# A change to a kernel

A Trainium2 kernel in raw Bass. Each change is traced through the code before it is run; then its result is given, and at the end why.

## The inputs

From the reference program:

~~~python
D_MODEL = 1024
BATCH = 1
SEQ = 256
DEPTH = 1
A_HEADS = 8
A_HEAD_DIM = 64
A_WIDTH = A_HEADS * A_HEAD_DIM
MOBA_BLOCK = 256
MOBA_TOPK = 3
MOBA_Q_CHUNK = 32
B_HEADS = 8
B_NOPE = 64
B_ROPE = 32
B_V = 64
B_WIDTH = B_HEADS * B_V
Q_LORA = 256
KV_LORA = 128
MLA_Q_BLOCK = 128
PEER_HEADS = 8
PEER_NKEYS = 128
PEER_EXPERTS = PEER_NKEYS * PEER_NKEYS
PEER_HALF = 128
PEER_QDIM = 2 * PEER_HALF
PEER_TOPK = 16
PEER_TOKEN_CHUNK = 128
ROPE_THETA = 10000.0
RMS_EPS = 1e-6
IN_WIDTHS = (A_WIDTH, A_WIDTH, A_WIDTH, Q_LORA, KV_LORA, B_ROPE, D_MODEL, D_MODEL)
IN_TOTAL = 3 * A_WIDTH + Q_LORA + KV_LORA + B_ROPE + 2 * D_MODEL
DEPTH_2 = 2
PLE_DIM = 256
N_EVEN = (DEPTH_2 + 1) // 2
N_ODD = DEPTH_2 // 2
A_WIDTH_2 = D_MODEL // 2
A_GROUPS = 4
A_GROUP_DIM = A_WIDTH_2 // A_GROUPS
A_CHUNK = 128
B_HEADS_2 = 4
B_HEAD_DIM = (D_MODEL // 2) // B_HEADS_2
B_WIDTH_2 = B_HEADS_2 * B_HEAD_DIM
B_CONV = 4
B_CHUNK = 64
C_HEADS = 8
C_HEAD_DIM = D_MODEL // (2 * C_HEADS)
Q_BLOCK = 128
def setup_inputs(seed=0):
    out = dict(first_inputs(seed))
    for name, value in second_inputs(seed + 1).items():
        if name != "x":
            out[name + "_2"] = value
    return out
def setup_inputs(seed=0):
    import zlib
    import numpy as np
    out = dict(_drawn_inputs(seed))
    spreads = {}
    factors = {'mix_norm_g': 7.725,
     'q_norm_g': 8.0,
     'kv_norm_g': 8.0,
     'ffn_norm_g': 26.08,
     'gmlp_v_gain_2': 3.643,
     'gdn_a_log_2': 3.092,
     'attn_q_gain_2': 2.991,
     'attn_k_gain_2': 3.301,
     'diff_lambda_2': 5.582,
     'ln_ple_2': 5.002}
    for name, (base, spread) in spreads.items():
        noise = np.random.default_rng([zlib.crc32(name.encode()), seed]).standard_normal(out[name].shape)
        drawn = base * np.exp(spread * noise) if base else spread * noise
        out[name] = __import__('jax').numpy.asarray(drawn.astype(out[name].dtype))
    for name, factor in factors.items():
        out[name] = (out[name] * factor).astype(out[name].dtype)
    return out
~~~

## The kernel

This version passes the check below. Parts that the changes do not touch are left out, as marked.

~~~python
from contextlib import ExitStack
import math
import numpy as np
import concourse.bass as bass
from concourse import mybir
F32 = mybir.dt.float32
F32R = mybir.dt.float32r
BF16 = mybir.dt.bfloat16
U32 = mybir.dt.uint32
I32 = mybir.dt.int32
ACT = mybir.ActivationFunctionType
ALU = mybir.AluOpType
AX_X = mybir.AxisListType.X
P = 128
SEQ, D = 256, 1024
NT = SEQ // P
KD = D // P
NEG = -1e30
LOWEST = -3.0e38
EPS = 1e-6
A_H, A_DH = 8, 64
B_H, B_NOPE, B_ROPE, B_V = 8, 64, 32, 64
B_DK = B_NOPE + B_ROPE
Q_LORA, KV_LORA = 256, 128
VC_W = 512 + Q_LORA + KV_LORA + B_ROPE
PE_H, NKEYS, TOPK = 8, 128, 16
G_H, G_DK, G_CH = 4, 128, 64
M_G = 4
C_H, C_DH = 8, 64
# ... lines 30 to 33 left out
LAM_INIT = 0.8 - 0.6 * math.exp(-0.3)
RING = 4
# ... lines 36 to 39 left out
R_START, R_QUERY, R_LAST, R_EVEN, R_MLP, R_PLE, R_ODD = 0, 1, 2, 3, (4, 7), (5, 8), 6
# ... lines 41 to 49 left out
R_KG = R_QG + 64
R_SG = R_KG + 64
R_LAM = R_SG + 128
R_ALOG = R_LAM + 256
R_DT = R_ALOG + 4
# ... lines 55 to 60 stand in the diff
        first[name] = len(plan)
        plan.extend((src, "row", k, c0, width) for k in blocks)
    def cols(name, src, blocks):
        first[name] = len(plan)
# ... lines 65 to 78 left out
    rows("v", "expert_v", range(NKEYS), 0, D)
    rows("zba", "w_in_e", range(KD), 2560, 520)
    cols("qkv_e", "w_qkv_e", range(12))
    rows("uv", "w_in_e", range(KD), 0, 1024)
# ... lines 83 to 91 stand in the diff
                plan.append((f"w_mlp1_{layer}", "col", f, 0, D))
            if f:
                plan.append((f"w_mlp2_{layer}", "row", f - 1, 0, D))
        rows(f"ple{layer}", f"w_ple_{layer}", range(PLE // P), 0, D)
        rows(f"gate{layer}", f"w_gate_{layer}", range(KD), 0, D)
# ... lines 97 to 103 stand in the diff
STEPS = SEQ // QUAD
LOOPED = HALF - 4
MLP_SKIP = 3
MLP_ROUNDS = (D_FF // P - 2) // 2
# ... lines 108 to 128 left out
def share(semaphore, signals):
    base, shared = 0, {}
    for name, count in signals:
        shared[name] = (semaphore, base)
        base += count
    return shared
SHARED = {
    **share("acc_read_dve", [("ev_" + g, 2 if g == "kvup" else 4) for g in (
        "qk", "vc", "qup", "kvup", "br_a", "br_b", "wout", "v", "out_e", "mlp0", "ple0",
        "v1", "out_o", "mlp1", "ple1")]),
    **share("raw_qk1", [("raw_q1", 4), ("raw_k1", 4)]),
    **share("acc_read_act", [("ev_ga", 4), ("ev_gb", 4), ("ev_zba", 2), ("ev_uv", 4), ("ev_gate0", 4),
# ... lines 141 to 151 stand in the diff
                          ("kbe", 1), ("o_ss", 2),
                          ("lam_exp", 1), ("qk_root", 2), ("o1_ss", 4)]),
    **share("small_dve", [("angles", 1), ("rope_a", 1), ("cn", 1), ("cT", 3), ("rope_q", 1),
# ... lines 155 to 161 stand in the diff
    **share("small_pe", [("gcT", 2), ("gcrow", 2), ("mix", 2)]),
}
def program(nc, ins, out):
    ctx = ExitStack()
    with ctx:
# ... lines 167 to 170 left out
        def sem(name):
            name = SHARED.get(name, (name, 0))[0]
            if name not in sems:
                sems[name] = ctx.enter_context(nc.semaphore(name))
            return sems[name]
        def upto(name, value):
            return value + SHARED.get(name, (name, 0))[1]
        KB = 1024
        BIG, HT, MISC = 48 * KB, 176 * KB, 192 * KB
        w_raw = at("w_raw", 0, [P, RING, 1024])
        w_hi = at("w_hi", 16 * KB, [P, RING, 1024], F32R)
        w_lo = at("w_lo", 32 * KB, [P, RING, 1024], F32R)
        hT_hi = at("hT_hi", HT, [P, KD, SEQ], F32R)
        hT_lo = at("hT_lo", HT + 8 * KB, [P, KD, SEQ], F32R)
# ... lines 185 to 190 left out
        ident = small("ident", [P, P])
# ... lines 192 to 208 left out
        causal1 = at("causal1", HOT2 + 2 * KB, [P, 3 * P])
# ... lines 210 to 215 left out
        rstd = small("rstd", [P, 2])
# ... lines 217 to 224 left out
        stat = small("stat", [P, 64])
        sq16 = small("sq16", [P, 16])
# ... lines 227 to 230 left out
        mx1 = small("mx1", [P, 16, 2])
        sum1 = small("sum1", [P, 16, 2])
# ... lines 233 to 238 left out
        X = big("X", 120, [P, NT, D])
# ... lines 240 to 242 left out
        VC = big("VC", 8, [P, NT, VC_W])
# ... lines 244 to 249 left out
        QB = big("QB", 48, [P, NT, B_H, B_DK])
# ... lines 251 to 286 left out
        rows = big("rows", 0, [P, R_ALL])
# ... lines 288 to 307 left out
        aT = big("aT", 101, [P, NT, G_H, P])
# ... lines 309 to 330 left out
        Q1 = big("Q1", 9, [P, NT, D])
        K1 = big("K1", 17, [P, NT, D])
        V1 = big("V1", 25, [P, NT, D])
        QKT = big("QKT", 33, [P, 16, SEQ])
        ALIBI = big("ALIBI", 49, [P, C_H, 3 * P])
        S1 = big("S1", 61, [P, 2, 3 * P])
        PR1 = big("PR1", 64, [P, 4, 3 * P])
        PT1 = big("PT1", 70, [P, 2, 3 * P])
        O1 = big("O1", 73, [P, NT, D])
        SQ = big("SQ", 81, [P, NT, D])
# ... lines 341 to 351 left out
        acc = [ctx.enter_context(nc.psum_tensor(f"acc{i}", [P, 512], F32)) for i in range(4)]
        col = [ctx.enter_context(nc.psum_tensor(f"col{i}", [P, 512], F32)) for i in range(2)]
        mb = [ctx.enter_context(nc.psum_tensor(f"mb{i}", [P, 512], F32)) for i in range(2)]
# ... lines 355 to 364 left out
        def have_rstd(eng, which, t=NT - 1):
            eng.wait_ge(sem("rstd"), NT * which + t + 1)
        iota_ps = acc[0][:, 0:P]
        first_ps = acc[0][:, P:P + SEQ]
        index_ps = acc[1]
# ... lines 370 to 375 stand in the diff
        sp_a, sp_e, sp_u, sp_l, sp_low, sp_sum = (mb[1][:, 8 * i:8 * i + 8] for i in range(6))
        block = ctx.enter_context(nc.Block())
        def src_of(j):
            name, kind, b, c0, width = PLAN[j]
# ... lines 380 to 400 left out
        def acc_full(eng, g, bank):
            if bank < 3:
                eng.wait_ge(sem("acc_full"), 3 * GROUPS.index(g) + bank + 1)
            else:
                used(eng, last_of[g])
        def used(eng, j, i=0):
            eng.wait_ge(sem(f"used{j % RING}"), upto(f"used{j % RING}", j // RING + i + 1))
        @block.sync
        def _(sp):
            sp.dma_start(X[:, 0, :], x_dram[:, 0, :]).then_inc(sem("x0_in"), 16)
            sp.dma_start(cols[:, :], ins["cols"]).then_inc(sem("cols_in"), 16)
            def load(j, src=None, i=0):
# ... lines 413 to 421 left out
                sp.dma_start(dst, src_of(j) if src is None else src).then_inc(sem(f"raw{s}"), 16)
            j = 0
            while j < len(PLAN):
# ... lines 425 to 428 left out
                if j == FIRST["query"] + 8:
                    sp.wait_ge(sem("ev_wout"), upto("ev_wout", 4))
                    sp.dma_start(x_spill, X[:, :, :]).then_inc(sem("x_spilled"), 16)
# ... lines 432 to 459 left out
        def _(pe):
            mm = nc.tensor.matmul
            def chunk_in(j, i=0):
                pe.wait_ge(sem(f"hi{j % RING}"), upto(f"hi{j % RING}", j // RING + i + 1))
                pe.wait_ge(sem(f"lo{j % RING}"), upto(f"lo{j % RING}", j // RING + i + 1))
# ... lines 465 to 483 left out
            def row_group(g, freed, hi=None, lo=None, blocks=None, norm=None, before=None,
                          stream=None):
                j0 = FIRST[g]
                hi = hi or (lambda k: lambda t: hT_hi[:, k, t * P:(t + 1) * P])
                lo = lo or (lambda k: lambda t: hT_lo[:, k, t * P:(t + 1) * P])
                count = last_of[g] - j0 + 1
                for k in range(count):
                    b = k if blocks is None else blocks[k]
                    if norm is not None:
                        block_in(norm, k)
                    if stream and b % 2 == 0:
                        pe.wait_ge(sem(stream + "_E"), upto(stream + "_E", b // 2 + 1))
                    if before and k in before[::2]:
                        before[before.index(k) + 1]()
                    row_chunk(j0 + k, 0, hi(b), lo(b), k == 0, k == count - 1, freed)
# ... lines 499 to 528 left out
            def fills(name, banks, n0=0):
                for b, parts in enumerate(banks):
                    if b + n0 >= 2:
                        pe.wait_ge(sem(name + "_E"), upto(name + "_E", b + n0 - 1))
                    for c, src in parts:
                        rows_, n = src.shape[1], src.shape[0]
                        m = pe.transpose(mb[b % 2][0:rows_, c:c + n], src, ident[:, :])
                    m.then_inc(sem(name + "_T"), 1)
            pe.wait_ge(sem("ident"), 2)
# ... lines 538 to 550 left out
                pe.wait_ge(sem("qa_E"), upto("qa_E", 4))
# ... lines 552 to 567 left out
                    pe.wait_ge(sem("masked"), u - 1)
# ... lines 569 to 586 left out
                pe.wait_ge(sem("pT_E"), upto("pT_E", u + 1))
# ... lines 588 to 765 left out
            pe.wait_ge(sem("tok_E"), upto("tok_E", 6))
# ... lines 767 to 789 left out
                    x.then_inc(sem("fT_T"), 1)
            pe.wait_ge(sem("fT_E"), upto("fT_E", 4))
            pe.wait_ge(sem("fT_A"), upto("fT_A", 4))
# ... lines 793 to 834 left out
            pe.wait_ge(sem("oc_E"), upto("oc_E", 2))
# ... lines 836 to 862 left out
            for k in range(KD // 2, KD):
                if k % 2 == 0:
                    pe.wait_ge(sem("oc_E"), upto("oc_E", k // 2 + 1))
# ... lines 866 to 900 left out
                row_group(f"gate{layer}", f"ev_ple{layer}", norm=turn)
            raw_T(T_MLP[0], "ev_out_e")
            mlp(0, "ev_out_e")
            gated_projection(0)
# ... lines 905 to 917 stand in the diff
                h, r = w // 2, slice(C_DH * (w % 2), C_DH * (w % 2) + C_DH)
                q, k = QKT[r, h, :], QKT[r, C_H + h, :]
                mm(col[w % 2][:, 0:P], q[:, 0:P], k[:, 0:P], start=True, stop=True)
# ... lines 921 to 946 stand in the diff
        @block.scalar
        def _(act):
            f = nc.scalar.activation
            counts = {}
            def then(ins, name):
                counts[name] = counts.get(name, 0) + 1
                ins.then_inc(sem(name), 1)
                act.wait_ge(sem(name), upto(name, counts[name]))
            def split(j, i=0):
                s = j % RING
                act.wait_ge(sem(f"raw{s}"), upto(f"raw{s}", (j // RING + 1 + i) * 16))
# ... lines 958 to 960 left out
                f(w_hi[:, s, 0:w], w_raw[:, s, 0:w], ACT.Copy).then_inc(sem(f"hi{s}"), 1)
            done = [0]
            def split_to(j):
                while done[0] < min(j, len(PLAN)):
                    split(done[0])
                    done[0] += 1
            def row_squares(name, rows_):
                for t in rows_:
                    for h in range(2):
                        act.wait_ge(sem(name), upto(name, 2 * t + h + 1))
                        c = slice(h * 512, (h + 1) * 512)
                        f(junk[:, t, c], X[:, t, c], ACT.Square, scale=D ** -0.5,
                          accum_out=ss[:, t, h:h + 1]).then_inc(sem("ss"), 1)
            def turned(turn, dst=hT_hi, first=None):
                for k in range(KD):
                    if k % 2 == 0:
                        act.wait_ge(sem("xnT"), 4 * turn + k // 2 + 1)
                    f(dst[:, k, :], banks_of(turn)[k // 2][:, (k % 2) * SEQ:(k % 2 + 1) * SEQ],
                      ACT.Copy, scale=gain_of(turn, k)).then_inc(sem("hT_hi"), 1)
                    if first and k == 1:
                        first()
            def evacuate(g, dst, func, ev, which):
                have_rstd(act, which)
                for t in range(NT):
                    for n in range(2):
                        acc_full(act, g, 2 * t + n)
                        o = dst(t, n)
                        f(o, acc[2 * t + n][:, 0:o.shape[1]], func,
                          scale=rstd[:, t:t + 1]).then_inc(sem(ev), 1)
            halves = lambda m: lambda t, n: m[:, t, n * 512:(n + 1) * 512]
            def stream_hi(name, fills=range(4)):
                for b in fills:
                    act.wait_ge(sem(name + "_T"), upto(name + "_T", b + 1))
                    f(hT_hi[:, 2 * b:2 * b + 2, :].rearrange("p k s -> p (k s)"), mb[b % 2][:, :],
                      ACT.Copy).then_inc(sem(name + "_H"), 1)
            act.wait_ge(sem("eps"), 1)
            nc.scalar.dma_start(X[:, 1, :], x_dram[:, 1, :]).then_inc(sem("x1_in"), 16)
# ... lines 998 to 1000 left out
            for t in range(NT):
                act.wait_ge(sem("x1_in" if t else "x0_in"), 16)
                for h in range(2):
                    c = slice(h * 512, (h + 1) * 512)
                    f(junk[:, t, c], X[:, t, c], ACT.Square, scale=D ** -0.5,
                      accum_out=ss[:, t, h:h + 1]).then_inc(sem("ss"), 1)
# ... lines 1007 to 1011 left out
            for t in range(NT):
                then(f(junk[:, 0, 0:Q_LORA], VC[:, t, 512:512 + Q_LORA], ACT.Square,
                       accum_out=stat[:, t:t + 1]), "css")
                then(f(junk[:, 0, 0:KV_LORA], VC[:, t, 768:768 + KV_LORA], ACT.Square,
                       accum_out=stat[:, 2 + t:3 + t]), "css")
# ... lines 1017 to 1024 left out
                  ACT.Copy).then_inc(sem("qa_E"), 1)
# ... lines 1026 to 1028 left out
            def copy_probs(u, dst, full, free, n, signal):
                act.wait_ge(sem(full), upto(full, n + 1))
                if n >= 2:
                    act.wait_ge(sem(free), upto(free, n - 1))
                f(dst[:, n % 2, :], mb[n % 2][:, 0:3 * P], ACT.Copy).then_inc(sem(signal), 1)
# ... lines 1034 to 1043 left out
                act.wait_ge(sem("masked"), u + 1)
# ... lines 1045 to 1178 left out
            act.wait_ge(sem("tok_E"), upto("tok_E", 4))
# ... lines 1180 to 1223 left out
                act.wait_ge(sem("fT_T"), upto("fT_T", n + 1))
                f(fT[:, n % 4, n // 4, :, :].rearrange("p h d -> p (h d)"), mb[1][:, :],
                  ACT.Copy).then_inc(sem("fT_A"), 1)
# ... lines 1227 to 1240 left out
            for t in range(NT):
                split_to(FIRST["out_e"] + (6 if t == 0 else KD))
                act.wait_ge(sem("o_E"), 2 * t + 2)
                for h in range(G_H):
                    x = f(decA[:, t, h, :], Ot[:, t, h, :], ACT.Square, scale=G_DK ** -0.5,
                          accum_out=stat[:, 4 * t + h:4 * t + h + 1])
# ... lines 1247 to 1250 left out
            def mlp(layer):
                j0 = FIRST[f"mlp{layer}"]
                f0 = layer * D_FF // P
                def relu2(blk, j, i, s):
# ... lines 1255 to 1257 left out
                    f(H_r[:, s, :], col[s][:, 0:SEQ], ACT.Relu).then_inc(sem("relu"), 1)
                    act.wait_ge(sem("relu"), blk + 1 + f0)
                    f(H_q[:, s, :], H_r[:, s, :], ACT.Square).then_inc(sem("square"), 1)
# ... lines 1261 to 1291 left out
            def head_squares(g):
                for t in range(NT):
                    for n in range(2):
                        act.wait_ge(sem("raw_" + g), upto("raw_" + g, 2 * t + n + 1))
                        f(SQ[:, t, n * 512:(n + 1) * 512], acc[2 * t + n][:, :], ACT.Square,
                          scale=rstd[:, t:t + 1]).then_inc(sem("ev_" + g), 1)
            for m, nxt in enumerate(("k1", "v1")):
                split_to(FIRST[nxt] + 3)
                have_rstd(act, R_ODD)
# ... lines 1301 to 1338 stand in the diff
            mlp(1)
            gated_projection(1)
            split_to(len(PLAN))
        @block.gpsimd
        def _(pool):
            g = nc.gpsimd
            counts = {}
            def then(ins, name):
                counts[name] = counts.get(name, 0) + 1
                ins.then_inc(sem(name), 1)
                pool.wait_ge(sem(name), upto(name, counts[name]))
            g.memset(epsc[:, :], EPS).then_inc(sem("eps"), 1)
# ... lines 1351 to 1362 left out
            def rest(j, i=0):
                s = j % RING
                pool.wait_ge(sem(f"hi{s}"), upto(f"hi{s}", j // RING + 1 + i))
# ... lines 1366 to 1368 left out
                g.tensor_tensor(w_lo[:, s, 0:w], w_raw[:, s, 0:w], w_hi[:, s, 0:w].bitcast(F32),
                                ALU.subtract).then_inc(sem(f"lo{s}"), 1)
# ... lines 1371 to 1413 left out
                        sem("rstd"), 1)
# ... lines 1415 to 1423 left out
                pool.wait_ge(sem("tok_E"), upto("tok_E", 6))
# ... lines 1425 to 1456 left out
            while j < len(PLAN):
                if j in norm_at:
                    row_rstd()
                if j == FIRST["zba"] + 3:
                    have_rstd(pool, R_LAST)
                    g.tensor_scalar(r12, rstd[:, :], 1.0, None, ALU.mult).then_inc(sem("r1_kept"), 1)
                if j == FIRST["zba"] + 5:
# ... lines 1464 to 1466 left out
                    g.tensor_tensor(r12, r12, rstd[:, :], ALU.mult).then_inc(sem("r12"), 1)
                for layer in range(2):
                    if j == FIRST[f"ple{layer}"]:
                        row_rstd()
                        have_rstd(pool, R_MLP[layer])
                        g.tensor_tensor(rsq, rstd[:, :], rstd[:, :], ALU.mult).then_inc(
# ... lines 1473 to 1483 left out
                if j == FIRST["out_e"]:
                    pool.wait_ge(sem("l2_ss"), upto("l2_ss", 1))
                    then(g.tensor_scalar(sq16[:, :], sq16[:, :], EPS, None, ALU.add), "pool")
                    g.tensor_tensor(sq16[:, :], sq16[:, :], minus_half[:, :], ALU.pow).then_inc(
# ... lines 1488 to 1500 stand in the diff
                    r = stat[:, 4 * t:4 * t + 4]
                    pool.wait_ge(sem("o_ss"), upto("o_ss", t + 1))
                    then(g.tensor_scalar(r, r, EPS, None, ALU.add), "pool")
                    g.tensor_tensor(r, r, minus_half[:, 0:4], ALU.pow).then_inc(sem("o_r"), 1)
# ... lines 1505 to 1507 left out
        def _(dve):
            v = nc.vector
            counts = {}
            def then(ins, name="dve"):
                counts[name] = counts.get(name, 0) + 1
                ins.then_inc(sem(name), 1)
                dve.wait_ge(sem(name), upto(name, counts[name]))
            def go(ins, name="dve"):
                counts[name] = counts.get(name, 0) + 1
                ins.then_inc(sem(name), 1)
# ... lines 1518 to 1526 left out
            def turned(turn, hi=hT_hi, lo=hT_lo, first=None):
                for k in range(KD):
                    if k % 2 == 0:
                        dve.wait_ge(sem("hT_hi"), KD * turn + k + 2)
                    v.scalar_tensor_tensor(
# ... lines 1532 to 1534 left out
                        op0=ALU.mult, op1=ALU.subtract).then_inc(sem("hT"), 1)
                    if first and k == 1:
                        first()
            def stream_T(name, fills=range(4)):
                for b in fills:
                    dve.wait_ge(sem(name + "_H"), upto(name + "_H", b + 1))
                    k = slice(2 * b, 2 * b + 2)
                    v.tensor_tensor(hT_lo[:, k, :].rearrange("p k s -> p (k s)"), mb[b % 2][:, :],
                                    hT_hi[:, k, :].bitcast(F32).rearrange("p k s -> p (k s)"),
                                    ALU.subtract).then_inc(sem(name + "_E"), 1)
# ... lines 1545 to 1549 left out
            def evac(g, dst, which=None):
                if which is not None:
                    have_rstd(dve, which)
                for t, n, a in banks(g):
                    o = dst(t, n)
                    if which is None:
                        i = v.tensor_copy(o, a[:, 0:o.shape[1]])
                    else:
                        i = v.tensor_scalar(o, a[:, 0:o.shape[1]], rstd[:, t:t + 1], None, ALU.mult)
                    (then if (t, n) == (1, 1) else go)(i, "ev_" + g)
            def half(m):
                return lambda t, n: m[:, t, n * 512:(n + 1) * 512]
            def residual(g, old=X):
                for t, n, a in banks(g):
                    c = slice(n * 512, (n + 1) * 512)
                    if g.startswith("mlp"):
                        x = v.scalar_tensor_tensor(out=X[:, t, c], in0=a[:, :], scalar=rsq[:, t:t + 1],
                                                   in1=old[:, t, c], op0=ALU.mult, op1=ALU.add)
                    else:
                        x = v.tensor_tensor(X[:, t, c], a[:, :], old[:, t, c], ALU.add)
                    x.then_inc(sem("ev_" + g), 1)
            def copies(name, fill_dst):
                for b, dst in enumerate(fill_dst):
                    dve.wait_ge(sem(name + "_T"), upto(name + "_T", b + 1))
                    then(v.tensor_copy(dst, mb[b % 2][0:dst.shape[0], 0:dst.shape[1]]), name + "_E")
# ... lines 1575 to 1628 left out
            def masked(dst, src, mask, top, scale, name):
                for t, (a, b) in enumerate(((0, P), (P, 3 * P))):
                    i = v.tensor_tensor_reduce(dst[:, a:b], src[:, a:b], mask[:, a:b], 1.0, LOWEST,
                                               ALU.add, ALU.max, top[:, t:t + 1])
                    if t == 0:
                        go(i)
                then(i)
                then(v.tensor_scalar(top, top, -scale, None, ALU.mult), name)
# ... lines 1637 to 1776 left out
            dve.wait_ge(sem("pk_T"), upto("pk_T", 1))
            then(v.tensor_copy(gT[:, :], mb[0][:, 0:SEQ]))
            then(v.tensor_copy(i1T[:, :], mb[0][:, SEQ:2 * SEQ]), "pk_E")
            dve.wait_ge(sem("pk_T"), upto("pk_T", 2))
# ... lines 1781 to 1923 left out
                dve.wait_ge(sem("fT_T"), upto("fT_T", n + 1))
# ... lines 1925 to 2023 left out
            def mlp(layer):
                j0 = FIRST[f"mlp{layer}"]
                f0 = layer * D_FF // P
                def squares(blk, s):
# ... lines 2028 to 2030 left out
                    v.tensor_tensor(H_lo[:, s, :], H_q[:, s, :], H_hi[:, s, :].bitcast(F32),
                                    ALU.subtract).then_inc(sem("H"), 1)
# ... lines 2033 to 2042 left out
            def gated_projection(layer):
                turned(T_PLE[layer])
                evac(f"ple{layer}", half(G2))
                for b in range(5):
# ... lines 2047 to 2050 left out
                    if b:
                        dve.wait_ge(sem("dve"), counts["dve"] - (b < 4))
                        t, c = (b - 1) // 2, slice(((b - 1) % 2) * 512, ((b - 1) % 2 + 1) * 512)
                        v.tensor_tensor(X[:, t, c], acc[b - 1][:, :], X[:, t, c], ALU.add).then_inc(
                            sem(f"x_ple{layer}"), 1)
            turned(T_MLP[0])
            mlp(0)
            gated_projection(0)
            turned(T_ODD)
            dve.wait_ge(sem("causal"), 6)
# ... lines 2061 to 2068 stand in the diff
                then(v.tensor_tensor_reduce(SQ[:, 0, 0:64], lam[0], lam[1], 1.0, 0.0, ALU.mult,
                                            ALU.add, stat[:, n:n + 1]), "lam_dots")
            assert R_KG == R_QG + C_DH
            dve.wait_ge(sem("hT"), KD * (T_ODD + 1))
            then(v.tensor_copy(head_gain, rows[:, R_QG:R_QG + 2 * C_DH]))
            have_rstd(dve, R_ODD)
            for m, (g, src) in enumerate((("q1", Q1), ("k1", K1))):
# ... lines 2076 to 2078 left out
                x = src[:, :, :].rearrange("p t (n d) -> p (t n) d", d=C_DH)
                y = SQ[:, :, :].rearrange("p t (n d) -> p (t n) d", d=C_DH)
                dve.wait_ge(sem("ev_" + g), upto("ev_" + g, 4))
                then(v.tensor_reduce(sq32[:, :], y, AX_X, ALU.add), "qk_ss")
# ... lines 2083 to 2145 stand in the diff
def kernel(**inputs):
    import concourse.bacc as bacc
    from concourse.bass_utils import run_bass_kernel_spmd
    a = {k: np.ascontiguousarray(x) for k, x in inputs.items()}
# ... lines 2150 to 2199 left out
    ins = {k: nc.dram_tensor(f"in_{k}", x.shape, mybir.dt.from_np(x.dtype),
# ... lines 2201 to 2205 left out
~~~

## The check

Each version is built for the chip and then run in the instruction-level simulator with its race detector on. The run must end, and the outputs must be finite and agree with the reference within bounds. A version can fail by a data race, a semaphore race, a deadlock, NaN or inf, wrong values, a read of memory that it has not written, or a refusal by the build. The simulator fills memory that was never written with NaN and refuses most reads of bytes that still belong to an earlier tile. The race detector takes semaphore waits and drains, with what follows from them, as order. Queue order serves between TensorE's matmuls and transposes, except in the row-tile case below; on another engine it does not order a compute instruction's write after an earlier compute instruction's read, whatever the distance. It also counts as data races, when nothing orders them, two engines on one PSUM bank and 32-partition quadrant, reads included; two matmuls from different row tiles of one tiling mode into one bank and quadrant; and two Pool instructions in which different Q7 cores both read or both write the same 16 partitions, the cores being counted from each operand's start partition. A wait on an engine's compute instruction covers its earlier compute instructions. Most reads of SBUF or PSUM bytes last written under another tensor's name are refused, padding included.

## Change 1, to the kernel above

~~~diff
--- before.py
+++ after.py
@@ -55,6 +55,7 @@
 R_ALL = R_DT + 4
 N_FREQ = A_DH // 2 + B_ROPE // 2
 ROWS_OVER = -(-R_ALL // SEQ)
+OUT_ORDER = [(0, 0), (0, 1), (1, 0), (1, 1), (0, 2), (1, 2), (0, 3), (1, 3)]
 def chunk_plan():
     plan, first = [], {}
     def rows(name, src, blocks, c0, width):
@@ -83,9 +84,13 @@
     rows("out_e", "w_out_e", range(KD), 0, D)
     for layer in range(2):
         if layer:
-            for n, name in enumerate(("q1", "k1", "v1")):
+            for n, name in enumerate(("q1", "k1")):
                 rows(name, "w_qkv_o", range(KD), n * D, D)
-            rows("out_o", "w_out_o", range(KD), 0, D)
+            first["v1"] = len(plan)
+            plan.extend(("w_qkv_o", "pair", b, 2 * D + 512 * n, D) for n in range(2)
+                        for b in range(KD // 2))
+            first["out_o"] = len(plan)
+            plan.extend(("w_out_o", "pair", b, 512 * n, D) for n, b in OUT_ORDER)
         first[f"mlp{layer}"] = len(plan)
         for f in range(D_FF // P + 1):
             if f < D_FF // P:
@@ -97,7 +102,7 @@
     return plan, first
 PLAN, FIRST = chunk_plan()
 GROUPS = ["qk", "vc", "ga", "qup", "kvup", "br_a", "br_b", "wout", "v", "zba", "uv", "out_e",
-          "mlp0", "ple0", "gate0", "q1", "k1", "v1", "out_o", "mlp1", "ple1", "gate1"]
+          "mlp0", "ple0", "gate0", "q1", "k1", "mlp1", "ple1", "gate1"]
 U0, V0 = FIRST["u"], FIRST["v"]
 HALF = NKEYS // 2
 QUAD = 4
@@ -141,11 +146,11 @@
                              ("ev_q1", 4), ("ev_k1", 4), ("ev_gate1", 4)]),
     **share("x_gated", [("x_ple0", 4), ("x_ple1", 4)]),
     **share("filled", [("qa_T", 4), ("c_T", 2), ("pT", 16), ("y_T", 2), ("m_T", 4),
-                       ("pk_T", 2), ("tok_T", 6), ("fT_T", 8), ("oc_T", 4), ("qk1_T", 8), ("aT", 8),
-                       ("o1_T", 4)]),
+                       ("pk_T", 2), ("tok_T", 6), ("fT_T", 8), ("oc_T", 4), ("qm_T", 4), ("km_T", 4),
+                       ("aT", 8)]),
     **share("fill_read_dve", [("qb_E", 8), ("yA_E", 2), ("y_E", 2), ("m_E", 4), ("pk_E", 2),
-                              ("tok_E", 6), ("fT_E", 4), ("oc_E", 4), ("qk1_E", 8), ("o1_E", 4)]),
-    **share("fill_read_act", [("qa_E", 4), ("pT_E", 16), ("fT_A", 4), ("aT_E", 8)]),
+                              ("tok_E", 6), ("fT_E", 4), ("oc_E", 4), ("km_E", 4), ("o1_E", 4)]),
+    **share("fill_read_act", [("qa_E", 4), ("pT_E", 16), ("fT_A", 4), ("qm_E", 4)]),
     **share("stream_hi", [("yA_H", 2), ("y_H", 2), ("m_H", 4), ("oc_H", 4), ("o1_H", 4)]),
     **share("small_act", [("trig", 1), ("crms", 2), ("best_exp", 1), ("alog", 1), ("sp_exp", 1), ("beta", 1),
                           ("sp_ln", 1), ("l2_ss", 1), ("egc", 1), ("v_ss", 1), ("qd", 1),
@@ -155,7 +160,7 @@
                           ("rope_k", 1), ("rope_b", 2), ("y", 4), ("best", 1), ("picks", 1),
                           ("x_final", 4), ("sp", 2), ("g_ready", 1), ("k_map", 1),
                           ("q_map", 1), ("kb_map", 1), ("kd_factor", 1), ("y0", 1), ("oc", 2), ("lam_dots", 2),
-                          ("o1", 2)]),
+                          ("o1", 4)]),
     **share("small_pool", [("l2_r", 1), ("v_mean", 1), ("vb", 1), ("v_r", 1), ("gv", 1), ("kd", 1),
                            ("dec_q", 1), ("zg", 1), ("o_r", 2),
                            ("o1_r", 4)]),
@@ -370,6 +375,7 @@
         is_ps = acc[1]
         gelu_ps = [acc[2], acc[3]]
         ba = stat[:, 0:16].rearrange("p (t n) -> p t n", t=NT)
+        inv1 = stat[:, 8:40].rearrange("p (w t) -> p w t", t=NT)
         head_r = col[0][:, 0:32]
         head_gain = col[1][:, 0:2 * C_DH]
         sp_x, sp_d, sp_r = stat[:, 40:48], sq32[:, 0:8], sq32[:, 16:24]
@@ -905,13 +911,33 @@
             raw_T(T_ODD, "x_ple0")
             row_group("q1", "x_ple0", norm=T_ODD)
             row_group("k1", "ev_q1")
-            row_group("v1", "ev_k1")
-            pe.wait_ge(sem("qk1"), 2)
-            fills("qk1", [[(kk * SEQ + t * P, (Q1 if b < 4 else K1)[:, t, (2 * (b % 4) + kk) * P:
-                                                                 (2 * (b % 4) + kk + 1) * P])
-                           for kk in range(2) for t in range(NT)] for b in range(8)])
-            pe.wait_ge(sem("qk1_E"), upto("qk1_E", 8))
-            pe.wait_ge(sem("ev_v1"), upto("ev_v1", 4))
+            def values_w(n, k):
+                j, kk = FIRST["v1"] + 4 * n + k // 2, k % 2
+                s = j % RING
+                if kk == 0:
+                    chunk_in(j)
+                w = slice(kk * 512, kk * 512 + 512)
+                for t in range(NT):
+                    o, rows_ = acc[2 * n + t], slice(t * P, (t + 1) * P)
+                    if k == 0:
+                        pe.wait_ge(sem("ev_k1"), upto("ev_k1", 2 * n + t + 1))
+                    mm(o[:, :], hT_hi[:, k, rows_], w_hi[:, s, w], start=k == 0, stop=False)
+                    mm(o[:, :], hT_hi[:, k, rows_], w_lo[:, s, w], start=False, stop=False)
+                    m = mm(o[:, :], hT_lo[:, k, rows_], w_hi[:, s, w], start=False, stop=k == KD - 1)
+                    if k == KD - 1 and t == 0:
+                        m.then_inc(sem("v1_full"), 1)
+                if kk:
+                    m.then_inc(sem(f"used{s}"), 1)
+            def head_maps(src):
+                return [[(kk * SEQ + t * P, src[:, t, (2 * b + kk) * P:(2 * b + kk + 1) * P])
+                         for kk in range(2) for t in range(NT)] for b in range(4)]
+            for k in range(KD):
+                if k == 4:
+                    pe.wait_ge(sem("qk1"), 1)
+                    fills("qm", head_maps(Q1))
+                values_w(0, k)
+            values_w(1, 0)
+            values_w(1, 1)
             def scores1(w):
                 if w >= 2:
                     pe.wait_ge(sem("masked1"), w - 1)
@@ -921,26 +947,84 @@
                 mm(col[w % 2][:, P:3 * P], q[:, P:2 * P], k, start=True, stop=True).then_inc(
                     sem("scores1"), 1)
             def head_values1(h):
-                pe.wait_ge(sem("aT_E"), upto("aT_E", h + 1))
+                pe.wait_ge(sem("aT_E"), h + 1)
+                if h % 4 == 0:
+                    pe.wait_ge(sem("ev_v1"), upto("ev_v1", 2 + h // 2))
+                if h >= 4 and h % 2 == 0:
+                    pe.wait_ge(sem("o1"), upto("o1", h // 2 - 1))
+                c = 256 * (h % 2)
                 values(h, PT1[:, h % 2, :], lambda kt: V1[:, kt, h * P:(h + 1) * P],
-                       lambda t: acc[2 * t + h // 4][:, (h % 4) * P:(h % 4 + 1) * P], "pv1")
-            for w in range(4):
-                scores1(w)
+                       lambda t: acc[h // 2 % 2][:, c + t * P:c + (t + 1) * P], "pv1")
+            def o1_map(b, bank):
+                pe.wait_ge(sem("o1"), upto("o1", b + 1))
+                for kk in range(2):
+                    for t in range(NT):
+                        m = pe.transpose(bank[:, kk * SEQ + t * P:kk * SEQ + (t + 1) * P],
+                                         O1[:, t, (2 * b + kk) * P:(2 * b + kk + 1) * P], ident[:, :])
+                m.then_inc(sem("o1_T"), 1)
+            out_bank = [[acc[2], acc[3]], [col[0], col[1]]]
+            def out_part(n, k, t):
+                s = (FIRST["out_o"] + OUT_ORDER.index((n, k // 2))) % RING
+                o, rows_ = out_bank[n][t], slice(t * P, (t + 1) * P)
+                w = slice(k % 2 * 512, k % 2 * 512 + 512)
+                mm(o[:, :], hT_hi[:, k, rows_], w_hi[:, s, w], start=k == 0, stop=False)
+                mm(o[:, :], hT_hi[:, k, rows_], w_lo[:, s, w], start=False, stop=False)
+                m = mm(o[:, :], hT_lo[:, k, rows_], w_hi[:, s, w], start=False, stop=k == KD - 1)
+                if k % 2 and t:
+                    m.then_inc(sem(f"used{s}"), 1)
+                elif k == KD - 1:
+                    m.then_inc(sem("out_full"), 1)
+            def out_w(n, k):
+                if k % 2 == 0:
+                    chunk_in(FIRST["out_o"] + OUT_ORDER.index((n, k // 2)))
+                    pe.wait_ge(sem("o1_E"), upto("o1_E", k // 2 + 1))
+                for t in range(NT):
+                    out_part(n, k, t)
+            pe.wait_ge(sem("qk1"), 2)
+            pe.wait_ge(sem("qm_E"), upto("qm_E", 4))
+            key_maps = head_maps(K1)
+            fills("km", key_maps[0:2])
+            pe.wait_ge(sem("km_E"), upto("km_E", 1))
+            scores1(0)
+            scores1(1)
+            fills("km", key_maps[2:4], n0=2)
+            scores1(2)
+            scores1(3)
+            pe.wait_ge(sem("km_E"), upto("km_E", 4))
             for h in range(C_H):
                 if h + 2 < C_H:
                     scores1(2 * h + 4)
                     scores1(2 * h + 5)
                 pe.wait_ge(sem("attn1"), h + 1)
+                if h in (5, 7):
+                    pe.wait_ge(sem("o1_E"), upto("o1_E", (h - 3) // 2))
                 causal_fills(h, PR1[:, (2 * h) % 4, :], "aT", "aT_E")
                 if h:
                     head_values1(h - 1)
+                if h in (4, 6):
+                    o1_map((h - 4) // 2, mb[1])
+                if h < 3:
+                    values_w(1, 2 * h + 2)
+                    values_w(1, 2 * h + 3)
+                if h in (5, 7):
+                    if h == 5:
+                        pe.wait_ge(sem("ev_v1"), upto("ev_v1", 4))
+                    out_w(0, h - 5)
+                    out_w(0, h - 4)
             head_values1(C_H - 1)
-            for part in range(2):
-                pe.wait_ge(sem("o1"), upto("o1", part + 1))
-                fills("o1", [[(kk * SEQ + t * P, O1[:, t, (4 * part + 2 * b + kk) * P:
-                                                    (4 * part + 2 * b + kk + 1) * P])
-                              for kk in range(2) for t in range(NT)] for b in range(2)], n0=2 * part)
-            row_group("out_o", None, stream="o1")
+            o1_map(2, mb[0])
+            pe.wait_ge(sem("masked1"), 2 * C_H)
+            for k in range(4):
+                out_w(1, k)
+            o1_map(3, mb[1])
+            for n in range(2):
+                for k in (4, 5):
+                    out_w(n, k)
+            for n in range(2):
+                out_w(n, 6)
+            for t in range(NT):
+                for n in range(2):
+                    out_part(n, KD - 1, t)
             raw_T(T_MLP[1], "ev_out_o")
             mlp(1, "ev_out_o")
             gated_projection(1)
@@ -1301,38 +1385,51 @@
                 if m == 1:
                     act.wait_ge(sem("qk_ss"), 1)
                 head_squares(("q1", "k1")[m])
-                split_to(FIRST[nxt] + 7)
+                split_to(FIRST[nxt] + (7 if m == 0 else 5))
                 if m == 0:
                     act.wait_ge(sem("lam_dots"), upto("lam_dots", 2))
                     f(stat[:, 2:4], stat[:, 0:2], ACT.Exp).then_inc(sem("lam_exp"), 1)
                 act.wait_ge(sem("qk_ss"), m + 1)
                 f(sq32[:, :], sq32[:, :], ACT.Sqrt, bias=epsc[:, 0:1], scale=1.0 / C_DH).then_inc(
                     sem("qk_root"), 1)
-            split_to(FIRST["out_o"] + 4)
-            def squares1(part):
-                act.wait_ge(sem("pv1"), 4 * part + 4)
-                for t in range(NT):
-                    for h in range(4):
-                        i = 8 * part + 4 * t + h
-                        x = f(SQ[:, t, (4 * part + h) * P:(4 * part + h + 1) * P],
-                              acc[2 * t + part][:, h * P:(h + 1) * P], ACT.Square, scale=P ** -0.5,
-                              accum_out=sq16[:, i:i + 1])
-                    x.then_inc(sem("o1_ss"), 1)
-            for w in range(2 * C_H):
-                act.wait_ge(sem("masked1"), w + 1)
-                if w >= 4:
-                    act.wait_ge(sem("aT"), upto("aT", (w - 4) // 2 + 1))
-                f(PR1[:, w % 4, 0:P], S1[:, w % 2, 0:P], ACT.Exp, bias=mx1[:, w, 0:1],
-                  accum_out=sum1[:, w, 0:1]).then_inc(sem("exp1a"), 1)
-                f(PR1[:, w % 4, P:3 * P], S1[:, w % 2, P:3 * P], ACT.Exp, bias=mx1[:, w, 1:2],
-                  accum_out=sum1[:, w, 1:2]).then_inc(sem("exp1"), 1)
-                if w % 2 and w > 1:
-                    copy_probs(0, PT1, "aT", "pv1", w // 2 - 1, "aT_E")
-                if w == 2 * (C_H // 2 + 1) + 1:
-                    squares1(0)
-            copy_probs(0, PT1, "aT", "pv1", C_H - 1, "aT_E")
-            squares1(1)
-            stream_hi("o1")
+            for b in range(4):
+                act.wait_ge(sem("qm_T"), upto("qm_T", b + 1))
+                f(QKT[:, 2 * b:2 * b + 2, :].rearrange("p a s -> p (a s)"), mb[b % 2][:, :],
+                  ACT.Copy).then_inc(sem("qm_E"), 1)
+            split_to(FIRST["v1"] + 8)
+            def squares1(p):
+                act.wait_ge(sem("pv1"), 2 * p + 2)
+                for hh in range(2):
+                    for t in range(NT):
+                        c = 256 * hh + t * P
+                        x = f(SQ[:, t, (2 * p + hh) * P:(2 * p + hh + 1) * P], acc[p % 2][:, c:c + P],
+                              ACT.Square, scale=inv1[:, 4 * p + 2 * hh, t:t + 1],
+                              accum_out=sq16[:, 4 * p + 2 * hh + t:4 * p + 2 * hh + t + 1])
+                x.then_inc(sem("o1_ss"), 1)
+            def o1_hi(b, bank):
+                act.wait_ge(sem("o1_T"), b + 1)
+                f(hT_hi[:, 2 * b:2 * b + 2, :].rearrange("p k s -> p (k s)"), bank[:, :],
+                  ACT.Copy).then_inc(sem("o1_H"), 1)
+            for h in range(C_H):
+                for w in (2 * h, 2 * h + 1):
+                    act.wait_ge(sem("masked1"), w + 1)
+                    if w >= 4:
+                        act.wait_ge(sem("aT"), upto("aT", (w - 4) // 2 + 1))
+                    f(PR1[:, w % 4, 0:P], S1[:, w % 2, 0:P], ACT.Exp, bias=mx1[:, w, 0:1], scale=-1.0,
+                      accum_out=sum1[:, w, 0:1]).then_inc(sem("exp1a"), 1)
+                    f(PR1[:, w % 4, P:3 * P], S1[:, w % 2, P:3 * P], ACT.Exp, bias=mx1[:, w, 1:2],
+                      scale=-1.0, accum_out=sum1[:, w, 1:2]).then_inc(sem("exp1"), 1)
+                if h < 4:
+                    split_to(FIRST["out_o"] + h + 1)
+                if h in (3, 5, 7):
+                    squares1((h - 3) // 2)
+                if h in (5, 7):
+                    o1_hi((h - 5) // 2, mb[1])
+            split_to(FIRST["out_o"] + 6)
+            squares1(3)
+            o1_hi(2, mb[0])
+            split_to(FIRST["out_o"] + 7)
+            o1_hi(3, mb[1])
             split_to(FIRST["mlp1"] + 3)
             row_squares("ev_out_o", (0,))
             turned(T_MLP[1])
@@ -1488,13 +1585,14 @@
                         sem("l2_r"), 1)
                 if j == FIRST["out_e"]:
                     delta_and_gmlp_maps()
-                if j == FIRST["out_o"] + 4:
-                    for n in range(2 * NT):
+                for n in range(4):
+                    if j == FIRST["out_o"] + (4, 4, 5, 6)[n]:
                         r = sq16[:, 4 * n:4 * n + 4]
                         pool.wait_ge(sem("o1_ss"), upto("o1_ss", n + 1))
-                        then(g.tensor_scalar(r, r, EPS, None, ALU.add), "pool")
+                        then(g.tensor_scalar(r, r, 1.0 / P, EPS, ALU.mult, ALU.add), "pool")
                         then(g.tensor_tensor(r, r, minus_half[:, 0:4], ALU.pow), "pool")
-                        g.tensor_scalar(r, r, 1.0 - LAM_INIT, None, ALU.mult).then_inc(
+                        r = r.rearrange("p (h t) -> p h t", h=2)
+                        g.tensor_tensor(r, r, inv1[:, 4 * n:4 * n + 4:2, :], ALU.mult).then_inc(
                             sem("o1_r"), 1)
                 if j in (FIRST["out_e"] + 6, FIRST["mlp0"]):
                     t = int(j == FIRST["mlp0"])
@@ -2061,8 +2159,8 @@
             dve.wait_ge(sem("iota"), 4)
             for h in range(C_H):
                 then(v.scalar_tensor_tensor(out=ALIBI[:, h, :], in0=dist[:, :],
-                                            scalar=-2.0 ** (-8.0 * (h + 1) / C_H), in1=causal1[:, :],
-                                            op0=ALU.mult, op1=ALU.add))
+                                            scalar=2.0 ** (-8.0 * (h + 1) / C_H), in1=causal1[:, :],
+                                            op0=ALU.mult, op1=ALU.subtract))
             for n in range(2):
                 lam = [rows[:, R_LAM + 64 * (2 * n + i):R_LAM + 64 * (2 * n + i + 1)]
                        for i in range(2)]
@@ -2083,63 +2181,99 @@
                 dve.wait_ge(sem("qk_root"), upto("qk_root", m + 1))
                 then(v.reciprocal(head_r, sq32[:, :]))
                 if m == 0:
-                    then(v.tensor_scalar(head_r, head_r, C_DH ** -0.5, None, ALU.mult))
+                    then(v.tensor_scalar(head_r, head_r, -C_DH ** -0.5, None, ALU.mult))
                 dve.wait_ge(sem("raw_" + g), upto("raw_" + g, 4))
                 then(v.tensor_tensor(x, x, over(head_r, [P, 32, C_DH], 2), ALU.mult))
                 then(v.tensor_tensor(x, x, over(head_gain[:, m * C_DH:(m + 1) * C_DH],
                                                 [P, 32, C_DH], 1), ALU.mult), "qk1")
             dve.wait_ge(sem("lam_exp"), upto("lam_exp", 1))
-            then(v.tensor_scalar(stat[:, 4:5], stat[:, 2:3], stat[:, 3:4], LAM_INIT, ALU.subtract,
-                                 ALU.add))
-            evac("v1", half(V1), R_ODD)
-            copies("qk1", [QKT[:, 2 * b:2 * b + 2, :].rearrange("p a s -> p (a s)")
-                           for b in range(8)])
+            then(v.tensor_scalar(stat[:, 4:5], stat[:, 3:4], stat[:, 2:3], LAM_INIT, ALU.subtract,
+                                 ALU.subtract))
+            sub_gain = rows[:, R_SG:R_SG + P]
+            then(v.tensor_scalar(sub_gain, sub_gain, 1.0 - LAM_INIT, None, ALU.mult))
+            copies("km", [QKT[:, 8 + 2 * b:10 + 2 * b, :].rearrange("p a s -> p (a s)")
+                          for b in range(4)])
+            def values_out(n):
+                for t in range(NT):
+                    if t == 0:
+                        dve.wait_ge(sem("v1_full"), n + 1)
+                    else:
+                        used(dve, FIRST["v1"] + 4 * n + 3)
+                    v.tensor_scalar(V1[:, t, n * 512:(n + 1) * 512], acc[2 * n + t][:, :],
+                                    rstd[:, t:t + 1], None, ALU.mult).then_inc(sem("ev_v1"), 1)
             def masked1(w):
                 dve.wait_ge(sem("scores1"), w + 1)
                 if w >= 2:
                     dve.wait_ge(sem("exp1"), w - 1)
-                masked(S1[:, w % 2, :], col[w % 2], ALIBI[:, w // 2, :], mx1[:, w, :], 1.0,
-                       "masked1")
-            def heads_out1(part):
-                for t in range(NT):
-                    dve.wait_ge(sem("o1_r"), upto("o1_r", NT * part + t + 1))
-                    for h in range(4):
-                        i, c = 8 * part + 4 * t + h, (4 * part + h) * P
+                for t, (a, b) in enumerate(((0, P), (P, 3 * P))):
+                    i = v.tensor_tensor_reduce(S1[:, w % 2, a:b], col[w % 2][:, a:b],
+                                               ALIBI[:, w // 2, a:b], 1.0, -LOWEST, ALU.add,
+                                               ALU.min, mx1[:, w, t:t + 1])
+                    if t == 0:
+                        go(i)
+                i.then_inc(sem("masked1"), 1)
+            def probs1(h):
+                dve.wait_ge(sem("aT"), upto("aT", h + 1))
+                if h >= 2:
+                    dve.wait_ge(sem("pv1"), h - 1)
+                v.tensor_copy(PT1[:, h % 2, :], mb[h % 2][:, 0:3 * P]).then_inc(sem("aT_E"), 1)
+            def heads_out1(p):
+                dve.wait_ge(sem("o1_r"), upto("o1_r", p + 1))
+                for hh in range(2):
+                    h = 2 * p + hh
+                    for t in range(NT):
                         x = v.scalar_tensor_tensor(
-                            out=O1[:, t, c:c + P], in0=acc[2 * t + part][:, h * P:(h + 1) * P],
-                            scalar=sq16[:, i:i + 1], in1=rows[:, R_SG:R_SG + P], op0=ALU.mult,
+                            out=O1[:, t, h * P:(h + 1) * P],
+                            in0=acc[p % 2][:, 256 * hh + t * P:256 * hh + (t + 1) * P],
+                            scalar=sq16[:, 2 * h + t:2 * h + t + 1], in1=sub_gain, op0=ALU.mult,
                             op1=ALU.mult)
-                then(x, "o1")
+                x.then_inc(sem("o1"), 1)
+            def o1_lo(b, bank):
+                dve.wait_ge(sem("o1_H"), upto("o1_H", b + 1))
+                k = slice(2 * b, 2 * b + 2)
+                v.tensor_tensor(hT_lo[:, k, :].rearrange("p k s -> p (k s)"), bank[:, :],
+                                hT_hi[:, k, :].bitcast(F32).rearrange("p k s -> p (k s)"),
+                                ALU.subtract).then_inc(sem("o1_E"), 1)
             masked1(0)
             masked1(1)
+            values_out(0)
             for h in range(C_H):
                 if h + 1 < C_H:
                     masked1(2 * h + 2)
                     masked1(2 * h + 3)
+                if h:
+                    probs1(h - 1)
+                if h in (5, 7):
+                    o1_lo((h - 5) // 2, mb[1])
                 dve.wait_ge(sem("exp1"), 2 * h + 2)
-                s01 = sum1[:, 2 * h:2 * h + 2, :]
-                then(v.reciprocal(s01, s01))
-                then(v.tensor_scalar(sum1[:, 2 * h + 1, :], sum1[:, 2 * h + 1, :], stat[:, 4:5],
-                                     None, ALU.mult))
+                then(v.reciprocal(inv1[:, 2 * h:2 * h + 2, :], sum1[:, 2 * h:2 * h + 2, :]))
+                then(v.scalar_tensor_tensor(out=sum1[:, 2 * h + 1, :], in0=inv1[:, 2 * h + 1, :],
+                                            scalar=stat[:, 4:5], in1=sum1[:, 2 * h, :], op0=ALU.mult,
+                                            op1=ALU.mult))
                 p0, p1 = PR1[:, (2 * h) % 4, :], PR1[:, (2 * h + 1) % 4, :]
-                halves = ((0, P), (P, 3 * P))
-                for t, (a, b) in enumerate(halves):
-                    i = v.tensor_scalar(p1[:, a:b], p1[:, a:b], sum1[:, 2 * h + 1, t:t + 1], None,
-                                        ALU.mult)
+                for t, (a, b) in enumerate(((0, P), (P, 3 * P))):
+                    i = v.scalar_tensor_tensor(out=p0[:, a:b], in0=p1[:, a:b],
+                                               scalar=sum1[:, 2 * h + 1, t:t + 1], in1=p0[:, a:b],
+                                               op0=ALU.mult, op1=ALU.add)
+                i.then_inc(sem("attn1"), 1)
+                if h == 3:
+                    values_out(1)
+                if h in (3, 5):
+                    heads_out1((h - 3) // 2)
+            probs1(C_H - 1)
+            heads_out1(2)
+            o1_lo(2, mb[0])
+            heads_out1(3)
+            o1_lo(3, mb[1])
+            for t in range(NT):
+                for n in range(2):
                     if t == 0:
-                        go(i)
-                then(i)
-                for t, (a, b) in enumerate(halves):
-                    i = v.scalar_tensor_tensor(out=p0[:, a:b], in0=p0[:, a:b],
-                                               scalar=sum1[:, 2 * h, t:t + 1], in1=p1[:, a:b],
-                                               op0=ALU.mult, op1=ALU.subtract)
-                    if t == 0:
-                        go(i)
-                then(i, "attn1")
-            heads_out1(0)
-            heads_out1(1)
-            stream_T("o1")
-            residual("out_o")
+                        dve.wait_ge(sem("out_full"), n + 1)
+                    else:
+                        used(dve, FIRST["out_o"] + OUT_ORDER.index((n, 3)))
+                    c = slice(n * 512, (n + 1) * 512)
+                    v.tensor_tensor(X[:, t, c], (acc[2 + t], col[t])[n][:, :], X[:, t, c],
+                                    ALU.add).then_inc(sem("ev_out_o"), 1)
             turned(T_MLP[1])
             mlp(1)
             gated_projection(1)
~~~

### Trace

1. Hunks, in order.
 - `OUT_ORDER`, and a new plan for v1 and out_o: 8 "pair" chunks each.
 - GROUPS loses v1 and out_o.
 - SHARED: qm_T/km_T/km_E/qm_E replace the qk1 fills, aT_E and o1_T become own semaphores, and o1 counts 4.
 - `inv1` is a view of stat 8:40.
 - PE: `values_w`, `head_maps`, `o1_map`, `out_part`, and a new head loop over acc, col and mb.
 - ACT: Q maps, `squares1` per head pair, `o1_hi`, exp with scale -1.
 - Pool: one norm step per pair, at out_o+4, +4, +5, +6.
 - DVE: negated ALIBI and q, min instead of max, `probs1`, `heads_out1` per pair, `o1_lo`, and a hand-written residual.

2. Chunks and ring. Does `used` still advance in ring order? `OUT_ORDER` places (0,0),(0,1),(1,0),(1,1) at 0..3 and (0,2),(1,2),(0,3),(1,3) at 4..7. PE runs out_w(0,0..1) and (0,2..3) in the loop, then (1,0..3), then (0,4..5), (1,4..5), then the k=6 and 7 parts. Slots are therefore released 0,1,2,3,4,5,6,7. For v1, `j = FIRST["v1"] + 4*n + k//2`, and `used` rises at kk=1. How the loader handles "pair" is in left-out lines; the kind is not introduced in the diff.

3. GROUPS. `acc_full` counts `3 * GROUPS.index(g)`. The new v1 and out_o code has `v1_full` and `out_full` and never calls `row_group`, so both sides fall by the same two groups, and mlp1's index agrees.

4. Shared bases. On PE the order is qm 4, km 4, aT 8, as in "filled". On DVE it is km_E 4 then o1_E 4, after oc_E. On ACT qm_E follows fT_A. ev_v1 gives 2+2 before ev_out_o's 4. `o1_T` and `aT_E` are waited raw, and as unshared names their base is 0. No increment meets another name's wait.

5. Signs. q is scaled by -1/8 (`-C_DH ** -0.5`) and ALIBI is slope*dist - causal1, so S1 = -(score). `ALU.min` from 3e38 yields -max. `Exp` with scale -1 and bias mx1 gives exp(s - max). Masked entries hold about +1e30, so exp gives 0. stat[4] = e2 - e1 - LAM_INIT = -lambda. sum1[2h+1] = -lambda*sum0/sum1, so p0 + p1*that = sum0*(p0/sum0 - lambda*p1/sum1). `inv1[:, 4p+2hh, t]` is 1/sum0 for head 2p+hh, and sq16 index 4p+2hh+t matches Pool's "(h t)" view. (1-LAM_INIT) has moved into `sub_gain`. The algebra agrees with the old form.

6. Q and K maps. PE waits `qk1` 1 before Q fills and `qk1` 2 before K fills and scores, so head_r in col[0] and head_gain in col[1] are finished. `qm_E` 4 frees mb. K fills 0,1 go out, then km_E 1, scores 0 and 1, and fills 2,3 after km_E 1 and 2. DVE's `copies("km")` finishes all four before masked1(0). Does scores1(2), needing masked1 1, block a fill? Both later fills precede it, so the cycle is absent. Scores 2,3 use map 9, from fill 0.

7. v1 banks. acc[2n+t] is entered at ev_k1 2n+t+1, which ACT raises in bank order after the raw copy. `values_out(0)` waits v1_full 1 and used(v1+3). head_values1(0) overwrites acc[0] only after ev_v1 2. h=4 waits ev_v1 4, covering V1 columns 512..1023, and o1 1. h=6 waits o1 2 for acc[1]. Four 128-column regions share a bank; head groups run one after another and `squares1(p)` waits pv1 2p+2, so ACT does not read while PE writes.

8. Head loop, h=0..3. ACT splits out_o+1 after exps 2,3 and needs used(v1+5), from values_w(1,3) at PE h=0, which needs only attn1 1. Split out_o+3 at h=3 needs values_w(1,7) at PE h=2: attn1 3, aT_E 2 from DVE h=2. Then squares1(0) meets pv1 2 from the same PE trip. Pool stands at j=out_o+4 after lo of out_o+3; n=0 fires o1_r 1, and n=1 then waits o1_ss 2. DVE h=3 gets o1_r 1. No cycle.

9. Middle, h=4,5. PE h=4: head_values1(3) waits aT_E 4, which also frees mb[1]; o1_map(0) then fills mb[1]. ACT h=5 runs squares1(1) on pv1 4 and o1_hi(0). DVE h=5 runs masked1(12),(13), probs1(4), o1_lo(0), then attn1 6. PE h=5 waits o1_E 1 before causal_fills(5) reuses mb[1]. out_w(0,0) writes acc[2],acc[3] after ev_v1 4. hT_hi was last read by values_w at h=2, before o1_T.

10. Tail. Splits out_o+4,+5 need used 0 (h=5) and 1 (h=7). Pool n=2 uses o1_ss 3 from h=7, n=3 uses o1_ss 4 after head_values1(7), which needs only probs1(7). o1_map(2) fills mb[0], free since aT_E 7. col is entered after masked1 16. out_w(1,1) frees the slot of out_o+6, and chunk 7 comes in `split_to(FIRST["mlp1"] + 3)` after o1_hi(3), whose o1_map(3) precedes any use of chunk 6. The tail progresses.

11. Operands. PT1 slot reuse waits pv1 h-1. PR1 slot reuse waits aT, after attn1 covers p1's read. S1 waits exp1 w-1. Pool touches only SBUF. Each DVE op has at most one PSUM tensor input. inv1 is written with `then` before ACT and Pool reach it through attn1, aT, pv1 and o1_ss.

12. Residual. Order (t,n) = 00,01,10,11; PE raises out_full for n=0,1 at t=0, then used(6), used(7). Matches. One place remains: col[1] is now read at the fourth increment, where out_o formerly lay wholly in acc. Could `raw_T(T_MLP[1], "ev_out_o")` write col[1] after fewer increments? `raw_T` and `banks_of` are left out, so the printed lines do not decide this. The Trainium skill's PSUM page makes an overlap in one bank and quadrant an error, so this place carries the remaining risk.

13. Weighing. No printed path ends in a cycle, an uncovered write or a changed value. The riskiest new access is the causal transpose at h=5 into mb[1] after o1_map; it closes by `pe.wait_ge(sem("o1_E"), upto("o1_E", (h - 3) // 2))`. The col[1] question stays as possible only. The forecast is a pass.

Verdict before the run: it passes the check (chance of passing: 66 in 100).

### Result

The version passed the check. It also gave the right result on a Trainium2 chip.

## Why change 1 passed

A near version failed with a data race:

~~~text
PsumBankConflict: PSUM bank conflict (core 0): DVE READ(mb0) and the earlier PE WRITE(mb0) both use PSUM bank 6, partitions 0-31, and nothing orders them: the earlier instruction is PE instruction #8654 and engine DVE is only synchronized with PE instructions through #8650.
Prior Instruction I-7064 :  PE Matmult out=[dt.float32@mb0_set+384:[[512, 128], [1, 128]]] in=[dt.float32@ident_54_set:[[128, 128], [1, 128]], dt.float32@K1_185_set+1408:[[2048, 128], [1, 128]]] start_tensor_calc=True stop_tensor_calc=True is_transpose=True tile_size=(128, 128) tile_position=(0, 0)  update:S[filled]++1
[cut]
~~~

From that version to this one:

~~~diff
--- before.py
+++ after.py
@@ -984,6 +984,5 @@
             pe.wait_ge(sem("qm_E"), upto("qm_E", 4))
             key_maps = head_maps(K1)
-            fills("km", key_maps[0:1])
-            fills("km", key_maps[1:2], n0=1)
+            fills("km", key_maps[0:2])
             pe.wait_ge(sem("km_E"), upto("km_E", 1))
             scores1(0)
~~~

The near version broke at the split of the K fills. `fills` picks the bank from its local index, `mb[b % 2]`; `n0` enters only the wait `if b + n0 >= 2`. `copies("km")` on DVE reads by global index, `mb[b % 2]` for b = 0..3.

Here `fills("km", key_maps[0:2])` puts maps 0 and 1 in mb[0] and mb[1]. `fills("km", key_maps[2:4], n0=2)` restarts at mb[0], in step with DVE, and waits km_E 1 and 2. That even split keeps it right.

The near version called `fills("km", key_maps[1:2], n0=1)`. Its local b is 0, so map 1 went into mb[0], and b + n0 = 1 gave no wait on km_E. The message names this: I-7064 writes `mb0_set+384` from K1 offset 1408 = 1024 + 384, which is t = 1, column block 3, the last transpose of map 1. The reader is not named by instruction; it is likely DVE's copy of map 0, as DVE was synchronized only through #8650, four before #8654.

The deciding rule, two engines unordered on one PSUM bank, comes from the message and the PSUM page; the bank choice comes from the code.

The trace in hindsight. Step 6 decided the K fills, closing them by `km_E` counts that recount correctly: fills 2 and 3 wait for 1 and 2. It never compared the bank `fills` picks with the one `copies` reads, which is what the near version broke; step 13 put the greatest risk at h=5 instead.

Step 8 is false in "needs only attn1 1": before that release PE also waits masked1 3 and 4 for scores 4 and 5, and `chunk_in` for v1+5. The masked1 waits are implied by attn1 1, and ACT splits v1+5 before its head loop, in `split_to(FIRST["v1"] + 8)`, so its conclusion stands.

Step 2 (the "pair" loader) and step 12 (`raw_T`, `banks_of`) rested on left-out lines; the pass settles both for the simulator, and the chip gave the right result.

To carry over. When a run of double-buffered PSUM fills is split into several calls, check that each call's local bank index still matches the consumer's global one, not just that the semaphore counts agree.
